# A change to a kernel

A Trainium2 kernel in Tile. Each change is traced through the code before it is run; then its result is given, and at the end why.

## The inputs

From the reference program:

~~~python
D_MODEL = 2048
BATCH = 1
SEQ = 256
DEPTH = 1
CTX_LEN = 256
GRID_W = 64
D_CONV = D_MODEL // 2
CONV_WIDTH = 31
CONV_PAD = (CONV_WIDTH - 1) // 2
D_HGRN = D_MODEL // 2
HGRN_HEAD_DIM = 128
HGRN_HEADS = D_HGRN // HGRN_HEAD_DIM
HGRN_CHUNK = 64
D_FF = 4 * D_MODEL
N_MOD = 6
EPS = 1e-6
D_IN = 5 * D_HGRN + 2 * D_CONV + 2 * D_MODEL
kernel_name = 'hybrid_conformer_hgrn2_diffusion_block'
_drawn_inputs = setup_inputs
def setup_inputs(seed: int = 0) -> dict:
    key = jax.random.key(seed)
    ks = jax.random.split(key, 24)
    f32 = jnp.float32
    def nrm(k, shape, scale):
        return jax.random.normal(k, shape, f32) * scale
    def gain(k, shape):
        return 1.0 + 0.05 * jax.random.normal(k, shape, f32)
    return {
        'x': nrm(ks[0], (BATCH, SEQ, D_MODEL), 1.0),
        'c': nrm(ks[1], (BATCH, D_MODEL), 1.0),
        'ctx': nrm(ks[2], (BATCH, CTX_LEN, D_MODEL), 1.0),
        'c_ctx': nrm(ks[3], (D_MODEL,), 1.0),
        'w_mod': nrm(ks[4], (DEPTH, D_MODEL, N_MOD * D_MODEL), 0.5 * D_MODEL ** -0.5),
        'b_mod': nrm(ks[5], (DEPTH, N_MOD * D_MODEL), 0.02),
        'norm_pre_mix': gain(ks[6], (DEPTH, D_MODEL)),
        'norm_post_mix': gain(ks[7], (DEPTH, D_MODEL)),
        'norm_pre_mlp': gain(ks[8], (DEPTH, D_MODEL)),
        'norm_post_mlp': gain(ks[9], (DEPTH, D_MODEL)),
        'w_in': nrm(ks[10], (DEPTH, D_MODEL, D_IN), D_MODEL ** -0.5),
        'conv_dw_w': nrm(ks[11], (DEPTH, CONV_WIDTH, D_CONV), CONV_WIDTH ** -0.5),
        'conv_dw_b': nrm(ks[12], (DEPTH, D_CONV), 0.02),
        'conv_ln_g': gain(ks[13], (DEPTH, D_CONV)),
        'conv_ln_b': nrm(ks[14], (DEPTH, D_CONV), 0.02),
        'conv_pw_w': nrm(ks[15], (DEPTH, D_CONV, D_MODEL), D_CONV ** -0.5),
        'hgrn_lb_logits': nrm(ks[16], (2, DEPTH + 1, D_HGRN), 0.5),
        'hgrn_norm_g': gain(ks[17], (DEPTH, D_HGRN)),
        'hgrn_out_w': nrm(ks[18], (DEPTH, D_HGRN, D_MODEL), D_HGRN ** -0.5),
        'w_out': nrm(ks[19], (DEPTH, D_MODEL, D_MODEL), D_MODEL ** -0.5),
        'mlp_w1': nrm(ks[20], (DEPTH, D_MODEL, D_FF), D_MODEL ** -0.5),
        'mlp_w2': nrm(ks[21], (DEPTH, D_FF, D_MODEL), D_FF ** -0.5),
    }
def setup_inputs(seed=0):
    import zlib
    import numpy as np
    out = dict(_drawn_inputs(seed))
    spreads = {}
    factors = {'ctx': 5.557,
     'c_ctx': 6.981,
     'norm_pre_mix': 3.022,
     'norm_post_mix': 3.584,
     'norm_pre_mlp': 3.554,
     'norm_post_mlp': 3.82,
     'conv_dw_b': 20.792,
     'conv_ln_g': 23.655,
     'conv_ln_b': 61.48,
     'hgrn_lb_logits': 6.371,
     'hgrn_norm_g': 5.442}
    for name, (base, spread) in spreads.items():
        noise = np.random.default_rng([zlib.crc32(name.encode()), seed]).standard_normal(out[name].shape)
        drawn = base * np.exp(spread * noise) if base else spread * noise
        out[name] = __import__('jax').numpy.asarray(drawn.astype(out[name].dtype))
    for name, factor in factors.items():
        out[name] = (out[name] * factor).astype(out[name].dtype)
    return out
~~~

## The kernel

This version passes the check below. Parts that the changes do not touch are left out, as marked.

~~~python
import collections
from contextlib import ExitStack
import numpy as np
import concourse.bass as bass
import concourse.tile as tile
from concourse import mybir
F32 = mybir.dt.float32
F32R = mybir.dt.float32r
I32 = mybir.dt.int32
U8 = mybir.dt.uint8
AF = mybir.ActivationFunctionType
ALU = mybir.AluOpType
P = 128
T = 256
D = 2048
KT = D // P
DH = 1024
NH = 8
CW = 31
PAD = 15
GW = 64
ROWS = T // GW
# ... lines 23 to 29 stand in the diff
         ("dww", 8 * CW), ("dwb", 8), ("lng", 8), ("lnb", 8), ("lbl", 32), ("hng", 8), ("ident", 128), ("sel", 2)]
_OFF = {}
_o = 0
for _n, _w in _PACK:
# ... lines 34 to 40 stand in the diff
        self.items = []
        self.done = 0
        self.ready = collections.deque()
    def add(self, ap):
        self.items.append((ap, None))
    def add_gemv(self, ap, fn):
        self.items.append((ap, fn))
    def prepare(self):
        ap, fn = self.items[self.done]
# ... lines 50 to 56 stand in the diff
            return
        hi = kn.wp.tile([P, TW], F32R, name="whi", tag="whi", bufs=AHEAD)
        lo = kn.wp.tile([P, TW], F32R, name="wlo", tag="wlo", bufs=AHEAD)
        nc.scalar.activation(out=hi, in_=raw, func=AF.Copy)
        nc.vector.tensor_tensor(lo, raw, hi.bitcast(F32), op=ALU.subtract)
        self.ready.append((hi, lo))
    def next(self):
        while len(self.ready) < AHEAD and self.done < len(self.items):
            self.prepare()
        while self.done < len(self.items) and self.items[self.done][1] is not None:
            self.prepare()
        return self.ready.popleft()
class Kernel:
    def __init__(self, ctx, tc, a, out):
# ... lines 71 to 74 left out
        self.wp = ctx.enter_context(tc.tile_pool(name="wp", bufs=1))
        self.pg = ctx.enter_context(tc.tile_pool(name="pg", bufs=1))
        self.sp = ctx.enter_context(tc.tile_pool(name="sp", bufs=1))
        self.cp = ctx.enter_context(tc.tile_pool(name="cp", bufs=1))
        self.ps = ctx.enter_context(tc.tile_pool(name="ps", bufs=1, space=bass.MemoryType.PSUM))
        self.bg = collections.deque()
        self.credit = 0.0
    def push(self, gen):
        self.bg.append(gen)
        return gen
    def step(self):
# ... lines 86 to 89 left out
    def pump(self, us):
        self.credit = min(self.credit + us, 6.0)
        while self.bg and self.credit > 0:
            self.step()
    def finish(self, gen):
        while gen in self.bg:
            self.step()
        self.credit = max(self.credit, -3.0)
    def page(self, dt, name):
        return self.pg.tile([P, PAGE], dt, name=name, tag="page", bufs=NPAGE)
    def acc(self):
        return self.ps.tile([P, 512], F32, name="acc", tag="acc", bufs=4)
    def misc(self):
# ... lines 103 to 111 stand in the diff
    def pages(self, n, dt, name):
        return [self.page(dt, f"{name}{j}") for j in range(n)]
    def split(self, src, hi, lo):
        self.nc.scalar.activation(out=hi, in_=src, func=AF.Copy)
        self.nc.vector.tensor_tensor(lo, src, hi.bitcast(F32), op=ALU.subtract)
# ... lines 117 to 121 left out
    def blocks(self, n, x, nk, evac, us, group=2):
        for b0 in range(0, n, group):
            acc = self.acc()
            for j in range(group):
                o = acc[:, j * T:(j + 1) * T]
                for h in range(nk // 8):
                    hi, lo = self.stream.next()
                    for k8 in range(8):
                        k = 8 * h + k8
                        s = slice(k8 * P, (k8 + 1) * P)
                        self.mm3(o, (hi[:, s], lo[:, s]), x(k), k == 0, k == nk - 1)
                    if h < nk // 8 - 1 or j < group - 1:
# ... lines 134 to 146 stand in the diff
        v = self.v
        x2, c2 = self.pages(4, F32, "x"), self.pages(4, F32, "ctx")
        for src, dst in (("x", x2), ("ctx", c2)):
            for j in range(4):
                nc.gpsimd.dma_start(dst[j][:, :TW], a[src][:, j * TW:(j + 1) * TW])
        masks = self.cp.tile([P, 7 * P], U8, name="masks")
        mi = self.page(I32, "masks_in")[:, :7 * P]
        nc.gpsimd.dma_start(mi, a["masks"])
        nc.vector.tensor_copy(masks, mi)
        self.masks = masks.rearrange("p (l t) -> p l t", l=7)
        self.ones = self.cp.tile([P, P], F32, name="ones")
        nc.vector.memset(self.ones, 1.0)
        self.mean = self.cp.tile([P, P], F32, name="mean")
# ... lines 160 to 173 stand in the diff
        s4v = s4.rearrange("p (k f) -> p f k", f=4)
        for i in range(2):
            self.split(sc[:, i * 16:(i + 1) * 16], s4v[:, 2 * i, :], s4v[:, 2 * i + 1, :])
        lbl = v["lbl"].rearrange("p (d l h) -> p d l h", d=2, l=2)
        self.lb = self.cp.tile([P, 16], F32, name="lb")
        self.lbm = self.cp.tile([P, 16], F32, name="lbm")
        mx = self.cp.tile([P, 16], F32, name="lb_mx")
        e2 = self.cp.tile([P, 32], F32, name="lb_e")
# ... lines 182 to 184 left out
        for l in range(2):
            nc.vector.tensor_tensor(e2v[:, l], lbl[:, :, l, :], mxv, op=ALU.subtract)
        nc.scalar.activation(out=e2, in_=e2, func=AF.Exp)
        nc.vector.tensor_tensor(mx, e2[:, 0:16], e2[:, 16:32], op=ALU.add)
        nc.vector.reciprocal(out=mx, in_=mx)
# ... lines 190 to 198 stand in the diff
            for _ in range(n):
# ... lines 200 to 227 stand in the diff
            for b in range(32):
                st.add(a["w1"][q * 32 + b])
                if b % 2:
                    gemv(1)
# ... lines 232 to 255 stand in the diff
        Bv = B.rearrange("p (i k) -> p i k", i=2)
        for ch in range(4):
            for which in (1, 0):
                ps = self.misc()
                for kq in range(8):
                    hi, lo = st.next()
                    for k2 in range(2):
                        k = 2 * kq + k2
# ... lines 264 to 268 left out
                nc.scalar.copy(out=row, in_=ps[0:4, :])
                pt = self.misc()
                for j in range(4):
                    nc.tensor.matmul(pt[:, 2 * j:2 * j + 2], row[:, j * P:(j + 1) * P], v["sel"][0:4, :], start=True, stop=True)
                dst = Av if which else Bv
                ks = slice(4 * ch, 4 * ch + 4)
                bm = v["bmod"][:, which * KT + 4 * ch:which * KT + 4 * ch + 4]
                for i in range(2):
# ... lines 277 to 314 stand in the diff
                    hi, lo = st.next()
                    for i, o in ((1, aC), (0, aL)):
                        for k8 in range(8):
                            k = 8 * hf + k8
# ... lines 319 to 389 stand in the diff
        uhv = []
        for u in uh:
            nc.gpsimd.memset(u[:, :2 * ROWS * RW], 0.0)
            uhv += [u[:, j * ROWS * RW:(j + 1) * ROWS * RW].rearrange("p (r w) -> p r w", r=ROWS) for j in range(2)]
        uvv = uv[:, :4 * T].rearrange("p (b t) -> p b t", b=4)
        def ev_cv(b, acc):
            sg = self.at(cgp, b, 2)
            if b < 4:
                for j in range(2):
                    nc.vector.tensor_tensor(uhv[b + j][:, :, PAD:PAD + GW], acc[:, j * T:(j + 1) * T].rearrange("p (r w) -> p r w", r=ROWS),
                                            sg[:, j * T:(j + 1) * T].rearrange("p (r w) -> p r w", r=ROWS), op=ALU.mult)
            else:
                nc.vector.tensor_tensor(uvv[:, b - 4:b - 2, :], acc.rearrange("p (b t) -> p b t", b=2), sg.rearrange("p (b t) -> p b t", b=2), op=ALU.mult)
# ... lines 403 to 432 stand in the diff
            z, y = self.at(gp[0], b, 2), self.at(gp[1], b, 2)
            nc.vector.tensor_tensor(y, acc, y, op=ALU.mult)
            nc.vector.tensor_tensor(z, z, y, op=ALU.add)
            self.split(z, self.at(zh, b, 2), self.at(zl, b, 2))
        rx = lambda k: (self.at(self.rh, k), self.at(self.rl, k))
        self.blocks(16, rx, 8, ev_ho, 1.4)
        xr = self.pages(4, F32, "xr")
# ... lines 440 to 443 left out
        def sum_sq(acc, src, first):
            sq = self.small(512, "sq2")
            nc.scalar.activation(out=sq, in_=src, func=AF.Square)
            if first:
                nc.vector.tensor_copy(acc, sq)
            else:
                nc.vector.tensor_tensor(acc, acc, sq, op=ALU.add)
        def total(acc):
            ms = self.misc()
# ... lines 453 to 459 stand in the diff
            sum_sq(ss, acc, b == 0)
        zx = lambda k: (self.at(zh, k), self.at(zl, k))
        self.blocks(16, zx, KT, ev_wo, 1.4)
        mv = self.modv.rearrange("p (i k) -> p i k", k=KT)
        gag = self.cp.tile([P, KT], F32, name="gag")
        nc.vector.tensor_tensor(gag, mv[:, 2], v["g_qm"], op=ALU.mult)
        A2 = self.cp.tile([P, KT], F32, name="A2")
        nc.vector.scalar_tensor_tensor(A2, mv[:, 4], 1.0, v["g_pl"], op0=ALU.add, op1=ALU.mult)
        rs = total(ss)
# ... lines 469 to 477 left out
        rs = total(ss2)
# ... lines 479 to 490 left out
        def up(q):
            uh_, ul_ = [], []
            hid[q] = (uh_, ul_)
            def ev(b, acc):
                if b % PB == 0:
                    uh_.append(self.page(F32R, "hidh"))
                    ul_.append(self.page(F32R, "hidl"))
                r = self.small(512, "relu")
                nc.scalar.activation(out=r, in_=acc, func=AF.Relu)
                sq = self.small(512, "rsq")
                nc.scalar.activation(out=sq, in_=r, func=AF.Square)
                self.split(sq, self.at(uh_, b, 2), self.at(ul_, b, 2))
            self.blocks(16, h2x, KT, ev, 1.4)
        def down(q):
            uh_, ul_ = hid[q]
            def ev(b, acc):
                y = self.at(y2, b, 2)
                if q == 0:
                    nc.scalar.copy(out=y, in_=acc)
                    return
                nc.vector.tensor_tensor(y, acc, y, op=ALU.add)
                if q == 3:
                    sum_sq(ss3, y, b == 0)
                    for i in range(2):
                        yi = self.at(y2, b + i)
# ... lines 516 to 522 stand in the diff
        rs = total(ss3)
        for b in range(0, KT, 2):
            y = self.at(y2, b, 2)
            nc.vector.tensor_tensor(kt_(y), kt_(y), bc(rs, 2), op=ALU.mult)
            nc.vector.tensor_tensor(y, y, self.at(xr, b, 2), op=ALU.add)
            nc.sync.dma_start(self.out[:, b * T:(b + 2) * T], y)
    def gemv(self, raw, i, k, h):
        nc = self.nc
        if k == 0:
            self.accv = self.page(F32, "gacc")
        acc = self.accv[:, :TW]
        s = self.sc[:, k:k + 1]
        if k == 0:
            nc.vector.tensor_scalar(out=acc, in0=raw, scalar1=s, scalar2=None, op0=ALU.mult)
        else:
            nc.vector.scalar_tensor_tensor(acc, raw, s, acc, op0=ALU.mult, op1=ALU.add)
        if k == KT - 1:
            ps = self.misc()
            for j in range(8):
# ... lines 542 to 677 stand in the diff
        dww = v["dww"].rearrange("p (b w) -> p b w", b=8)
        for b in range(8):
            o = self.at(y, b).rearrange("p (r w) -> p r w", r=ROWS)
            bias = v["dwb"][:, b:b + 1]
            if b < 4:
                nc.vector.tensor_scalar(out=o, in0=uhv[b][:, :, PAD:PAD + GW], scalar1=dww[:, b, PAD:PAD + 1], scalar2=bias, op0=ALU.mult, op1=ALU.add)
# ... lines 684 to 708 left out
        mu = self.small(T, "lnmu")
        nc.scalar.copy(out=mu, in_=m[:, :T])
        for j in range(2):
            nc.vector.tensor_tensor(kt_(y[j]), kt_(y[j]), bc(mu), op=ALU.subtract)
        yield 2.2
        sq = self.pages(2, F32, "lnsq")
        for j in range(2):
# ... lines 716 to 722 stand in the diff
        for b in range(8):
            o = self.at(y, b)
            nc.vector.tensor_scalar(out=o, in0=o, scalar1=v["lng"][:, b:b + 1], scalar2=v["lnb"][:, b:b + 1], op0=ALU.mult, op1=ALU.add)
        yield 1.6
# ... lines 727 to 737 stand in the diff
_IN = [("pack", (P, NPACK), F32), ("x", (P, KT * T), F32), ("ctx", (P, KT * T), F32), ("masks", (P, 7 * P), I32),
       ("wm0", (64, P, TW), F32), ("wm1", (128, P, TW), F32), ("wi0", (16, P, TW), F32), ("wi1", (160, P, TW), F32),
       ("wpw", (16, P, TW), F32), ("who", (16, P, TW), F32), ("wo", (32, P, TW), F32), ("w1", (128, P, TW), F32), ("w2", (128, P, TW), F32)]
def _masks():
# ... lines 742 to 750 stand in the diff
           hgrn_out_w, w_out, mlp_w1, mlp_w2):
    import concourse.bacc as bacc
    from concourse.bass_utils import run_bass_kernel_spmd
    f = lambda v: np.ascontiguousarray(np.asarray(v))
    cols = lambda v: f(v).reshape(-1, P).T
    def cb(w):
        w = f(w)
        kt, n = w.shape[0] // P, w.shape[1] // P
# ... lines 759 to 772 left out
    wm, wi, w2 = f(w_mod)[0], f(w_in)[0], f(mlp_w2)[0]
# ... lines 774 to 797 left out
~~~

## The check

Each version is built for the chip and then run in the instruction-level simulator with its race detector on. The run must end, and the outputs must be finite and agree with the reference within bounds. A version can fail by a data race, a semaphore race, a deadlock, NaN or inf, wrong values, a read of memory that it has not written, or a refusal by the build. The simulator fills memory that was never written with NaN and refuses most reads of bytes that still belong to an earlier tile. Tile gives a tile its slot at its first write; tiles of one tag take their slots in the order in which the code first writes them, while other ready work may be reordered; a deadlock over slots is found when the kernel is built.

## Change 1, to the kernel above

~~~diff
--- before.py
+++ after.py
@@ -23,7 +23,7 @@
 EPS = 1e-6
 TW = 1024
 PAGE = 1032
-NPAGE = 34
+NPAGE = 29
 AHEAD = 3
 PB = 4
 _PACK = [("c", 16), ("cc", 16), ("bmod", 96), ("g_pm", 16), ("g_qm", 16), ("g_pl", 16), ("g_ql", 16),
@@ -34,7 +34,7 @@
     _OFF[_n] = (_o, _w)
     _o += _w
 NPACK = _o
-LEVELS = (128, 64, 32, 16, 8, 4, 2, 1)
+LEVELS = (1, 2, 4, 8, 16, 32, 64)
 class Stream:
     def __init__(self, kn):
         self.kn = kn
@@ -50,7 +50,7 @@
         self.done += 1
         kn = self.kn
         nc = kn.nc
-        raw = kn.wp.tile([P, TW], F32, name="raw", tag="raw", bufs=4)
+        raw = kn.wp.tile([P, TW], F32, name="raw", tag="raw", bufs=5)
         nc.sync.dma_start(raw, ap)
         if fn is not None:
             fn(raw)
@@ -103,9 +103,9 @@
         return self.ps.tile([P, 512], F32, name="misc", tag="misc", bufs=4)
     def small(self, n, name):
         if n <= T:
-            return self.sp.tile([P, T], F32, name=name, tag="t1", bufs=5)[:, :n]
-        if n <= 520:
-            return self.sp.tile([P, 520], F32, name=name, tag="t2", bufs=8)[:, :n]
+            return self.sp.tile([P, T], F32, name=name, tag="t1", bufs=8)[:, :n]
+        if n <= 512:
+            return self.sp.tile([P, 512], F32, name=name, tag="t2", bufs=8)[:, :n]
         return self.page(F32, name)[:, :n]
     def at(self, pages, b, n=1):
         return pages[b // PB][:, (b % PB) * T:(b % PB + n) * T]
@@ -134,13 +134,12 @@
                         self.pump(us)
             evac(b0, acc)
             self.pump(us)
-    def rstd(self, ms, n, out, bufs_scale):
+    def rstd(self, ms, out, scale):
         nc = self.nc
-        nc.scalar.activation(out=out, in_=ms, func=AF.Ln, scale=bufs_scale, bias=self.eps)
-        nc.scalar.activation(out=out, in_=out, func=AF.Exp, scale=-0.5)
+        nc.scalar.activation(out=out, in_=ms, func=AF.Sqrt, scale=scale, bias=self.eps)
+        nc.vector.reciprocal(out=out, in_=out)
     def run(self):
         nc, a = self.nc, self.a
-        nc.scalar.preload_act_table_set("natural_log_exp_and_others")
         pack = self.cp.tile([P, NPACK], F32, name="pack")
         nc.sync.dma_start(pack, a["pack"])
         self.v = {n: pack[:, o:o + w] for n, (o, w) in _OFF.items()}
@@ -160,14 +159,10 @@
         nc.vector.memset(self.mean, 1.0 / DH)
         self.eps = self.cp.tile([P, 1], F32, name="eps")
         nc.vector.memset(self.eps, EPS)
-        self.zero = self.cp.tile([P, T], F32, name="zero")
-        nc.vector.memset(self.zero, 0.0)
         self.modv = self.cp.tile([P, 6 * KT], F32, name="modv")
         cc = pack[:, 0:32]
         sc = self.cp.tile([P, 32], F32, name="silu_c")
-        nc.scalar.activation(out=sc, in_=cc, func=AF.Exp, scale=-1.0)
-        nc.vector.tensor_scalar(out=sc, in0=sc, scalar1=1.0, scalar2=None, op0=ALU.add)
-        nc.vector.reciprocal(out=sc, in_=sc)
+        nc.scalar.activation(out=sc, in_=cc, func=AF.Sigmoid)
         nc.vector.tensor_tensor(sc, sc, cc, op=ALU.mult)
         self.sc = sc
         s4 = self.cp.tile([P, KT * 4], F32R, name="s4")
@@ -190,9 +185,12 @@
         nc.vector.tensor_tensor(self.lb, e2[:, 0:16], mx, op=ALU.mult)
         nc.vector.tensor_scalar(out=self.lbm, in0=self.lb, scalar1=-1.0, scalar2=1.0, op0=ALU.mult, op1=ALU.add)
         st = self.stream = Stream(self)
-        for c in (4, 0, 5, 1, 6, 2, 7, 3):
-            for kq in range(8):
-                st.add(a["wm0"][c * 8 + kq])
+        for c in range(4):
+            for which in (4, 0):
+                for kq in range(8):
+                    st.add(a["wm0"][(which + c) * 8 + kq])
+            for j in range(2):
+                st.add(a["wi0"][2 * c + j])
         gem = [(i, k, h) for i in range(4) for h in range(2) for k in range(KT)]
         gq = collections.deque(gem)
         def gemv(n):
@@ -200,28 +198,35 @@
                 if gq:
                     i, k, h = gq.popleft()
                     st.add_gemv(a["wm1"][(i * KT + k) * 2 + h], lambda raw, i=i, k=k, h=h: self.gemv(raw, i, k, h))
-        for j in range(16):
-            st.add(a["wi0"][j])
         def w_in(b):
             for h in range(2):
                 st.add(a["wi1"][2 * b + h])
-        for h in range(8):
+        def w_forget(h):
             for b in (h, 8 + h):
                 w_in(b)
-                gemv(4)
+                gemv(2)
         for b in range(16, 32):
             w_in(b)
             gemv(1)
-        for b in range(40, 48):
+        for h in range(4):
+            w_forget(h)
+        for j in range(8, 16):
+            st.add(a["wi0"][j])
+            gemv(1)
+        for h in range(4, 8):
+            w_forget(h)
+        for b in [*range(40, 48), *range(32, 40)]:
             w_in(b)
             gemv(1)
-        for b in [*range(32, 40), *range(48, 80)]:
+        for b in range(48, 80):
             w_in(b)
-            if b % 5 < 1:
+            if b % 2 < 1:
                 gemv(1)
         for nm in ("wpw", "who"):
             for b in range(16):
                 st.add(a[nm][b])
+                if b % 4 == 0:
+                    gemv(1)
         for b in range(32):
             st.add(a["wo"][b])
         def w1(q):
@@ -232,24 +237,29 @@
         def w2(q):
             for b in range(32):
                 st.add(a["w2"][q * 32 + b])
-        w1(0); w1(1); w2(0); w1(2); w2(1); w1(3); w2(2); w2(3)
+        for q in range(4):
+            w1(q)
+            w2(q)
         assert not gq
         bc = lambda r, n: r.rearrange("p (o t) -> p o t", o=1).broadcast_to([P, n, T])
         xn = []
         for nm, pg in (("x", x2), ("ctx", c2)):
             ms = self.misc()
-            for k in range(KT):
-                sq = self.small(T, "sq")
-                nc.scalar.activation(out=sq, in_=self.at(pg, k), func=AF.Square)
-                nc.tensor.matmul(ms[:, :T], self.ones, sq, start=(k == 0), stop=(k == KT - 1))
+            for j in range(4):
+                sq = self.page(F32, "sq")
+                nc.scalar.activation(out=sq[:, :TW], in_=pg[j][:, :TW], func=AF.Square)
+                for k in range(PB):
+                    nc.tensor.matmul(ms[:, :T], self.ones, sq[:, k * T:(k + 1) * T], start=(j + k == 0), stop=(j * PB + k == KT - 1))
             rs = self.small(T, "rs")
-            self.rstd(ms[:, :T], T, rs, 1.0 / D)
+            self.rstd(ms[:, :T], rs, 1.0 / D)
             for j in range(4):
                 xv = pg[j][:, :TW].rearrange("p (k t) -> p k t", t=T)
                 nc.vector.tensor_tensor(xv, xv, bc(rs, PB), op=ALU.mult)
             xn.append(pg)
         hh = [self.pages(4, F32R, f"h{i}") for i in range(2)]
         hl = [self.pages(4, F32R, f"l{i}") for i in range(2)]
+        def hx(i):
+            return lambda k: (self.at(hh[i], k), self.at(hl[i], k))
         A = self.cp.tile([P, 2 * KT], F32, name="A")
         Av = A.rearrange("p (i k) -> p i k", i=2)
         B = self.cp.tile([P, 2 * KT], F32, name="B")
@@ -277,38 +287,38 @@
                     nc.vector.tensor_tensor(dst[:, i, ks], pt[:, 0:8].rearrange("p (j i) -> p i j", i=2)[:, i], bm, op=ALU.add)
                     if which:
                         nc.vector.scalar_tensor_tensor(dst[:, i, ks], dst[:, i, ks], 1.0, v["g_pm"][:, ks], op0=ALU.add, op1=ALU.mult)
-            for i in (1, 0):
+            for i in (0, 1):
                 for k in range(4 * ch, 4 * ch + 4):
                     s = self.at(xn[i], k)
                     nc.vector.tensor_scalar(out=s, in0=s, scalar1=Av[:, i, k:k + 1], scalar2=Bv[:, i, k:k + 1], op0=ALU.mult, op1=ALU.add)
                 self.split(xn[i][ch][:, :TW], hh[i][ch][:, :TW], hl[i][ch][:, :TW])
-        def hx(i):
-            return lambda k: (self.at(hh[i], k), self.at(hl[i], k))
-        hlat, hctx = hx(0), hx(1)
-        self.vp = [self.pages(2, F32, f"v{i}") for i in range(2)]
-        for ch in range(2):
-            accs = [self.acc() for _ in range(4)]
-            for kq in range(8):
-                hi, lo = st.next()
-                for k2 in range(2):
-                    k = 2 * kq + k2
-                    s = slice(k2 * 512, (k2 + 1) * 512)
-                    for i in range(2):
-                        xh, xl = hx(i)(k)
-                        for tb in range(2):
-                            ts_ = slice(tb * P, (tb + 1) * P)
-                            o = accs[2 * i + tb]
-                            nc.tensor.matmul(o, xh[:, ts_], hi[:, s], start=(k == 0), stop=False)
-                            nc.tensor.matmul(o, xh[:, ts_], lo[:, s], start=False, stop=False)
-                            nc.tensor.matmul(o, xl[:, ts_], hi[:, s], start=False, stop=(k == KT - 1))
-                self.pump(3.0)
-            for i in range(2):
-                for tb in range(2):
-                    nc.scalar.copy(out=self.vp[i][tb][:, ch * 512:ch * 512 + 512], in_=accs[2 * i + tb])
-        self.pk = [None] * 4
-        self.S = self.pages(2, F32, "S")
-        gates = []
+            if ch == 0:
+                values = self.values(0, hx)
+            next(values)
+        self.hx = hx
+        hlat = hx(0)
+        for _ in values:
+            pass
+        self.qp = self.pages(2, F32, "q")
+        self.sg = self.pages(2, F32, "silu_g")
+        def ev_q(b, acc):
+            sg = self.small(512, "sg")
+            nc.scalar.activation(out=sg, in_=acc, func=AF.Sigmoid)
+            nc.vector.scalar_tensor_tensor(self.at(self.qp, b, 2), acc, P ** -0.5, sg, op0=ALU.mult, op1=ALU.mult)
+        def ev_g(b, acc):
+            sg = self.small(512, "sg")
+            nc.scalar.activation(out=sg, in_=acc, func=AF.Sigmoid)
+            for j in range(2):
+                s = slice(j * T, (j + 1) * T)
+                nc.vector.scalar_tensor_tensor(self.at(self.sg, b + j), acc[:, s], v["hng"][:, b + j:b + j + 1], sg[:, s], op0=ALU.mult, op1=ALU.mult)
+        self.blocks(8, hlat, KT, ev_q, 1.4)
+        self.blocks(8, hlat, KT, ev_g, 1.4)
+        self.on = []
+        heads = []
         for h in range(NH):
+            if h == 4:
+                for _ in self.values(1, hx):
+                    self.pump(3.0)
             aL, aC = self.acc(), self.acc()
             for d in range(2):
                 for hf in range(2):
@@ -319,71 +329,20 @@
                             s = slice(k8 * P, (k8 + 1) * P)
                             self.mm3(o[:, d * T:(d + 1) * T], (hi[:, s], lo[:, s]), hx(i)(k), k == 0, k == KT - 1)
                     if (d, hf) != (1, 1):
-                        self.pump(2.6)
-            e = self.small(4 * T, "fg")
-            ev = e.rearrange("p (d i t) -> p d i t", d=2, i=2)
-            for i, o in ((1, aC), (0, aL)):
-                nc.scalar.activation(out=ev[:, :, i, :], in_=o.rearrange("p (d t) -> p d t", d=2), func=AF.Exp, scale=-1.0)
-            gates.append(self.push(self.forget(h, e)))
-            self.pump(2.6)
-        self.qp = self.pages(2, F32, "q")
-        qg = []
-        def silu_from(acc, dst, fin):
-            raw = self.small(512, "sraw")
-            e = self.small(512, "sexp")
-            nc.scalar.activation(out=e, in_=acc, func=AF.Exp, scale=-1.0)
-            nc.scalar.copy(out=raw, in_=acc)
-            nc.vector.tensor_scalar(out=e, in0=e, scalar1=1.0, scalar2=None, op0=ALU.add)
-            yield 0.4
-            nc.vector.reciprocal(out=e, in_=e)
-            yield 3.3
-            fin(raw, e)
-            yield 0.7
-        def ev_q(b, acc):
-            dst = self.at(self.qp, b, 2)
-            g = silu_from(acc, dst, lambda raw, e: nc.vector.scalar_tensor_tensor(dst, raw, P ** -0.5, e, op0=ALU.mult, op1=ALU.mult))
-            next(g)
-            qg.append(self.push(g))
-        self.blocks(8, hlat, KT, ev_q, 1.4)
-        for g in gates:
-            self.finish(g)
-        self.sg = self.pages(2, F32, "silu_g")
-        self.rh, self.rl = [], []
-        for g in qg:
-            self.finish(g)
-        hgen = [self.heads(hp) for hp in range(4)]
-        self.hq = collections.deque(hgen)
-        def ev_g(b, acc):
-            dst = self.at(self.sg, b, 2)
-            def fin(raw, e):
-                for j in range(2):
-                    s = slice(j * T, (j + 1) * T)
-                    nc.vector.scalar_tensor_tensor(dst[:, s], raw[:, s], v["hng"][:, b + j:b + j + 1], e[:, s], op0=ALU.mult, op1=ALU.mult)
-            g = silu_from(acc, dst, fin)
-            next(g)
-            self.bg.appendleft(g)
-            sgg.append(g)
-        sgg = []
-        for g in hgen[:2]:
-            self.push(g)
-        self.blocks(8, hlat, KT, ev_g, 1.4)
-        for g in hgen[2:]:
-            self.push(g)
+                        self.pump(2.9)
+            e = self.page(F32, "fg")
+            nc.scalar.activation(out=e[:, T:3 * T], in_=aL, func=AF.Sigmoid)
+            nc.scalar.activation(out=e[:, :TW].rearrange("p (i t) -> p i t", t=T)[:, 0::3, :], in_=aC.rearrange("p (d t) -> p d t", d=2), func=AF.Sigmoid)
+            heads.append(self.push(self.head(h, e, self.vp)))
+            if h > 2:
+                self.finish(heads[h - 3])
+            self.pump(2.9)
+        for j in range(2):
+            heads.append(self.push(self.readout(j)))
         cgp = self.pages(2, F32, "cg")
-        cgg = []
         def ev_cg(b, acc):
-            dst = self.at(cgp, b, 2)
-            nc.scalar.activation(out=dst, in_=acc, func=AF.Exp, scale=-1.0)
-            def g():
-                nc.vector.tensor_scalar(out=dst, in0=dst, scalar1=1.0, scalar2=None, op0=ALU.add)
-                nc.vector.reciprocal(out=dst, in_=dst)
-                yield 3.7
-            gg = g()
-            self.bg.appendleft(gg)
-            cgg.append(gg)
+            nc.scalar.activation(out=self.at(cgp, b, 2), in_=acc, func=AF.Sigmoid)
         self.blocks(8, hlat, KT, ev_cg, 1.4)
-        for g in cgg:
-            self.finish(g)
         uh = self.pages(2, F32, "uh")
         uv = self.page(F32, "uv")
         RW = GW + 2 * PAD
@@ -403,30 +362,21 @@
         self.blocks(8, hlat, KT, ev_cv, 1.4)
         conv = self.push(self.conv(uhv, uvv))
         gp = [[], []]
-        gate = [[], []]
         def ev_gate(i):
             def ev(b, acc):
                 if b % PB == 0:
                     gp[i].append(self.page(F32, "gate"))
-                dst = self.at(gp[i], b, 2)
-                nc.scalar.activation(out=dst, in_=acc, func=AF.Exp, scale=-1.0)
-                def g():
-                    nc.vector.tensor_scalar(out=dst, in0=dst, scalar1=1.0, scalar2=None, op0=ALU.add)
-                    nc.vector.reciprocal(out=dst, in_=dst)
-                    yield 3.7
-                gate[i].append(self.push(g()))
+                nc.scalar.activation(out=self.at(gp[i], b, 2), in_=acc, func=AF.Sigmoid)
             return ev
         self.blocks(16, hlat, KT, ev_gate(0), 1.4)
         self.blocks(16, hlat, KT, ev_gate(1), 1.4)
         self.finish(conv)
-        for g in gate[0]:
-            self.finish(g)
         def ev_pw(b, acc):
             z = self.at(gp[0], b, 2)
             nc.vector.tensor_tensor(z, acc, z, op=ALU.mult)
         cx = lambda k: (self.at(self.ch, k), self.at(self.cl, k))
         self.blocks(16, cx, 8, ev_pw, 1.4)
-        for g in hgen + gate[1]:
+        for g in heads:
             self.finish(g)
         zh, zl = self.pages(4, F32R, "zh"), self.pages(4, F32R, "zl")
         def ev_ho(b, acc):
@@ -453,7 +403,7 @@
             for j in range(2):
                 nc.tensor.matmul(ms[:, :T], self.ones, acc[:, j * T:(j + 1) * T], start=(j == 0), stop=(j == 1))
             r = self.small(T, "rs")
-            self.rstd(ms[:, :T], T, r, 1.0 / D)
+            self.rstd(ms[:, :T], r, 1.0 / D)
             return r
         def ev_wo(b, acc):
             nc.scalar.copy(out=self.at(yp, b, 2), in_=acc)
@@ -516,7 +466,10 @@
                         nc.vector.tensor_scalar(out=yi, in0=yi, scalar1=gag2[:, b + i:b + i + 1], scalar2=None, op0=ALU.mult)
             ux = lambda k: (self.at(uh_, k), self.at(ul_, k))
             self.blocks(16, ux, KT, ev, 1.4)
-        up(0); up(1); down(0); up(2); down(1); up(3); down(2)
+        for q in range(3):
+            up(q)
+            down(q)
+        up(3)
         gag2 = self.cp.tile([P, KT], F32, name="gag2")
         nc.vector.tensor_tensor(gag2, mv[:, 5], v["g_ql"], op=ALU.mult)
         down(3)
@@ -542,136 +495,127 @@
                 nc.tensor.matmul(ps[:, j:j + 1], acc[:, j * P:(j + 1) * P], self.ones[:, 0:1], start=True, stop=True)
             o = (2 + i) * KT + 8 * h
             nc.vector.tensor_tensor(self.modv[:, o:o + 8], ps[:, 0:8], self.v["bmod"][:, o:o + 8], op=ALU.add)
-    def forget(self, h, e):
+    def values(self, ch, hx):
         nc = self.nc
-        hp, hi = h // 2, h % 2
-        if self.pk[hp] is None:
-            self.pk[hp] = (self.page(F32, f"sum{hp}"), self.page(F32, f"k{hp}"))
-            nc.vector.memset(self.pk[hp][0][:, :4 * 257].rearrange("p (j t) -> p j t", j=4)[:, :, 0:1], 0.0)
-        pv, kv = self.pkv(hp)
-        ev = e.rearrange("p (d i t) -> p d i t", d=2, i=2)
-        nc.vector.tensor_scalar(out=e, in0=e, scalar1=1.0, scalar2=None, op0=ALU.add)
-        yield 0.6
+        accs = [self.acc() for _ in range(4)]
+        for kq in range(8):
+            hi, lo = self.stream.next()
+            for k2 in range(2):
+                k = 2 * kq + k2
+                s = slice(k2 * 512, (k2 + 1) * 512)
+                for i in range(2):
+                    xh, xl = hx(i)(k)
+                    for tb in range(2):
+                        ts_ = slice(tb * P, (tb + 1) * P)
+                        o = accs[2 * i + tb]
+                        nc.tensor.matmul(o, xh[:, ts_], hi[:, s], start=(k == 0), stop=False)
+                        nc.tensor.matmul(o, xh[:, ts_], lo[:, s], start=False, stop=False)
+                        nc.tensor.matmul(o, xl[:, ts_], hi[:, s], start=False, stop=(k == KT - 1))
+            if kq % 2:
+                if kq == 7:
+                    self.vp = self.pages(2, F32, f"v{ch}")
+                    for i in range(2):
+                        for tb in range(2):
+                            nc.scalar.copy(out=self.vp[i][:, tb * 512:(tb + 1) * 512], in_=accs[2 * i + tb])
+                yield
+    def head(self, h, e, vp):
+        nc = self.nc
+        ev = e[:, :TW].rearrange("p (i t) -> p i t", t=T)
         for d in range(2):
-            s = e[:, d * 512:(d + 1) * 512]
-            nc.vector.reciprocal(out=s, in_=s)
-            yield 3.3
+            s = e[:, 2 * d * T:2 * (d + 1) * T]
             nc.vector.tensor_scalar(out=s, in0=s, scalar1=self.lbm[:, 8 * d + h:8 * d + h + 1], scalar2=self.lb[:, 8 * d + h:8 * d + h + 1],
                                     op0=ALU.mult, op1=ALU.add)
-            yield 0.4
-        lf = self.small(4 * T, "lf")
-        lfv = lf.rearrange("p (d i t) -> p d i t", d=2, i=2)
-        nc.scalar.activation(out=lf, in_=e, func=AF.Ln)
-        kc = self.small(2 * T, "kc")
-        kcv = kc.rearrange("p (d t) -> p d t", d=2)
-        nc.scalar.activation(out=kcv, in_=ev[:, :, 1, :], func=AF.Copy, scale=-1.0, bias=1.0)
-        nc.scalar.activation(out=kv[:, :, hi, :], in_=ev[:, :, 0, :], func=AF.Copy, scale=-1.0, bias=1.0)
-        pc = self.small(2 * 257, "pc")
-        pcv = pc.rearrange("p (d t) -> p d t", d=2)
-        nc.vector.memset(pcv[:, :, 0:1], 0.0)
-        for d in range(2):
-            nc.vector.tensor_tensor_scan(pcv[:, d, 1:257], lfv[:, d, 1, :], self.zero, 0.0, op0=ALU.add, op1=ALU.add)
-            nc.vector.tensor_tensor_scan(pv[:, d, hi, 1:257], lfv[:, d, 0, :], self.zero, 0.0, op0=ALU.add, op1=ALU.add)
-            yield 1.2
-        ec = self.small(2 * T, "ec")
-        nc.scalar.activation(out=ec[:, 0:T], in_=pcv[:, 0, 1:257], func=AF.Exp, scale=-1.0, bias=pcv[:, 0, 256:257])
-        nc.scalar.activation(out=ec[:, T:2 * T], in_=pcv[:, 1, 0:256], func=AF.Exp)
-        nc.vector.tensor_tensor(ec, ec, kc, op=ALU.mult)
+        yield 0.7
+        x6 = self.sp.tile([P, 6 * T], F32, name="x6", tag="x6", bufs=2)
+        nc.scalar.activation(out=x6[:, 0:2 * T], in_=e[:, 0:2 * T], func=AF.Copy, scale=-1.0, bias=1.0)
+        nc.scalar.activation(out=x6[:, 4 * T:6 * T], in_=e[:, 2 * T:4 * T], func=AF.Copy, scale=-1.0, bias=1.0)
+        q = self.at(self.qp, h)
+        nc.vector.tensor_tensor(x6[:, 2 * T:4 * T].rearrange("p (i t) -> p i t", t=T), ev[:, 2:0:-1, :],
+                                q.rearrange("p (o t) -> p o t", o=1).broadcast_to([P, 2, T]), op=ALU.mult)
+        ks = self.small(T, "ksum")
+        nc.vector.tensor_tensor(ks, x6[:, T:2 * T], x6[:, 4 * T:5 * T], op=ALU.add)
+        yield 1.0
+        sc = self.small(512, "sc")
+        sc4 = sc.rearrange("p (c t) -> p c t", c=4)
+        def halves(o, step, n, m):
+            return bass.AP(x6.tensor, x6.offset + o, [x6.ap[0], [2 * m, n // (2 * m)], [step + m, 2], [1, m]])
+        for n, m in enumerate((0, 1, 2, 4, 8, 16, 32, 64, 128)):
+            ps = self.misc()
+            if 0 < m < 128:
+                left = self.small(T, "left")
+                nc.scalar.copy(out=left.rearrange("p (n s m) -> p n s m", s=2, m=m), in_=halves(T, 3 * T, T, m))
+            for b in range(2):
+                if m == 0:
+                    w, r = ks[:, b * P:(b + 1) * P], q[:, b * P:(b + 1) * P]
+                elif m < 128:
+                    w, r = left[:, b * P:(b + 1) * P], halves(2 * T + b * P, T, P, m)
+                else:
+                    w = x6[:, T:T + P] if b == 0 else x6[:, 4 * T + P:5 * T]
+                    r = x6[:, 3 * T + P:4 * T] if b == 0 else x6[:, 2 * T:2 * T + P]
+                nc.tensor.matmul(ps[:, b * P:(b + 1) * P], w, r, start=True, stop=True)
+            pv = ps[:, :T].rearrange("p (b t) -> p b t", b=2)
+            if m == 0:
+                nc.scalar.copy(out=sc4[:, 0::3, :], in_=pv)
+            elif m == 128:
+                nc.scalar.copy(out=sc4[:, 1:3, :], in_=pv)
+            else:
+                nc.vector.copy_predicated(sc4[:, 0::3, :], self.masks[:, n - 1:n, :].broadcast_to([P, 2, P]), pv)
+            if m == 0:
+                yield 0.1
+                continue
+            lo = x6[:, 0:3 * T].rearrange("p (n w) -> p n w", w=2 * m)[:, :, 0:m]
+            hi = x6[:, 3 * T:6 * T].rearrange("p (n w) -> p n w", w=2 * m)[:, :, m:2 * m]
+            d = e[:, 0:4 * T].rearrange("p (n w) -> p n w", w=2 * m)
+            nb = 3 * T // (2 * m)
+            no = T // (2 * m)
+            nc.vector.tensor_tensor(lo, lo, d[:, 0:nb, m:m + 1].broadcast_to([P, nb, m]), op=ALU.mult)
+            nc.vector.tensor_tensor(hi, hi, d[:, no:no + nb, 0:1].broadcast_to([P, nb, m]), op=ALU.mult)
+            if m < 128:
+                nc.vector.tensor_tensor(d[:, :, 0:1], d[:, :, 0:1], d[:, :, m:m + 1], op=ALU.mult)
+            yield 1.6
         pt = self.misc()
-        for j in range(4):
-            nc.tensor.transpose(out=pt[:, j * P:(j + 1) * P], in_=ec[:, j * P:(j + 1) * P], identity=self.v["ident"])
-        kt = self.small(2 * T, "kt")
+        for j, o in enumerate((0, P, 5 * T, 5 * T + P)):
+            nc.tensor.transpose(out=pt[:, j * P:(j + 1) * P], in_=x6[:, o:o + P], identity=self.v["ident"])
+        kt = self.small(512, "kt")
         nc.scalar.copy(out=kt, in_=pt)
+        c = (h % 4) * P
         ps = self.misc()
         for d in range(2):
             for tb in range(2):
                 nc.tensor.matmul(ps[:, d * P:(d + 1) * P], kt[:, (2 * d + tb) * P:(2 * d + tb + 1) * P],
-                                 self.vp[1][tb][:, h * P:(h + 1) * P], start=(tb == 0), stop=(tb == 1))
-        nc.scalar.copy(out=self.at(self.S, h), in_=ps[:, 0:2 * P])
-        yield 0.6
-    def pkv(self, hp):
-        s, k = self.pk[hp]
-        return (s[:, :4 * 257].rearrange("p (d h t) -> p d h t", d=2, h=2),
-                k[:, :4 * T].rearrange("p (d h t) -> p d h t", d=2, h=2))
-    def heads(self, hp):
+                                 vp[1][:, tb * 512 + c:tb * 512 + c + P], start=(tb == 0), stop=(tb == 1))
+        st = self.small(T, "state")
+        nc.scalar.copy(out=st, in_=ps[:, 0:T])
+        yield 0.1
+        po = self.misc()
+        o = po[:, :T]
+        for d in range(2):
+            nc.tensor.matmul(o, st[:, d * P:(d + 1) * P], x6[:, (3 - d) * T:(4 - d) * T], start=(d == 0), stop=False)
+        for sb in range(2):
+            nc.tensor.matmul(o, vp[0][:, sb * 512 + c:sb * 512 + c + P], sc[:, sb * T:(sb + 1) * T], start=False, stop=(sb == 1))
+        if h % PB == 0:
+            self.on.append(self.page(F32, "o"))
+        nc.scalar.copy(out=self.at(self.on, h), in_=o)
+        yield 0.1
+    def readout(self, j):
         nc = self.nc
-        pv, kv = self.pkv(hp)
-        q = self.at(self.qp, 2 * hp, 2)
-        sc = self.small(4 * 512 // 2, "sc")
-        sc4 = sc.rearrange("p (h c t) -> p h c t", h=2, c=4)
-        for m in LEVELS:
-            x = self.small(4 * T, "lr")
-            xv = x.rearrange("p (w h n s m) -> p w h n s m", w=2, h=2, s=2, m=m)
-            n = T // (2 * m)
-            lo0 = pv[:, :, :, 0:256].rearrange("p d h (n s m) -> p d h n s m", s=2, m=m)
-            hi1 = pv[:, :, :, 1:257].rearrange("p d h (n s m) -> p d h n s m", s=2, m=m)
-            bnd = [lo0[:, d, :, :, 1, 0:1].broadcast_to([P, 2, n, m]) for d in range(2)]
-            nc.vector.tensor_tensor(xv[:, 0, :, :, 0, :], bnd[0], hi1[:, 0, :, :, 0, :], op=ALU.subtract)
-            nc.vector.tensor_tensor(xv[:, 0, :, :, 1, :], lo0[:, 1, :, :, 1, :], bnd[1], op=ALU.subtract)
-            nc.vector.tensor_tensor(xv[:, 1, :, :, 0, :], bnd[1], lo0[:, 1, :, :, 0, :], op=ALU.subtract)
-            nc.vector.tensor_tensor(xv[:, 1, :, :, 1, :], hi1[:, 0, :, :, 1, :], bnd[0], op=ALU.subtract)
-            yield 1.4
-            nc.scalar.activation(out=x, in_=x, func=AF.Exp)
-            kn = kv.rearrange("p d h (n s m) -> p d h n s m", s=2, m=m)
-            for s in range(2):
-                nc.vector.tensor_tensor(xv[:, 0, :, :, s, :], xv[:, 0, :, :, s, :], kn[:, s, :, :, s, :], op=ALU.mult)
-            nc.vector.tensor_tensor(x[:, 512:], x[:, 512:], q, op=ALU.mult)
-            yield 1.3
-            self.scores(x[:, :512], x[:, 512:], sc4, m)
-            yield 0.6
-        ksum = self.small(512, "ksum")
-        ksv = ksum.rearrange("p (h t) -> p h t", h=2)
-        nc.vector.tensor_tensor(ksv, kv[:, 0], kv[:, 1], op=ALU.add)
-        self.scores(ksum, q, sc4, 0)
-        qe = self.small(4 * T, "qe")
-        qv = qe.rearrange("p (d h t) -> p d h t", d=2, h=2)
-        nc.scalar.activation(out=qv[:, 0], in_=pv[:, 0, :, 1:257], func=AF.Exp)
-        for h in range(2):
-            nc.scalar.activation(out=qv[:, 1, h, :], in_=pv[:, 1, h, 0:256], func=AF.Exp, scale=-1.0, bias=pv[:, 1, h, 256:257])
-        for d in range(2):
-            nc.vector.tensor_tensor(qe[:, d * 512:(d + 1) * 512], qe[:, d * 512:(d + 1) * 512], q, op=ALU.mult)
-        yield 2.4
-        po = self.misc()
-        for h in range(2):
-            hd = 2 * hp + h
-            o = po[:, h * T:(h + 1) * T]
-            for d in range(2):
-                nc.tensor.matmul(o, self.at(self.S, hd)[:, d * P:(d + 1) * P], qv[:, d, h, :], start=(d == 0), stop=False)
-            for sb in range(2):
-                nc.tensor.matmul(o, self.vp[0][sb][:, hd * P:(hd + 1) * P], sc[:, h * 512 + sb * 256:h * 512 + (sb + 1) * 256],
-                                 start=False, stop=(sb == 1))
-        sq = self.small(512, "sq2")
-        nc.scalar.activation(out=sq, in_=po, func=AF.Square)
-        ms = self.misc()
-        nc.tensor.matmul(ms, self.ones, sq, start=True, stop=True)
-        rs = self.small(512, "rs2")
-        self.rstd(ms, 512, rs, 1.0 / P)
-        nc.vector.tensor_tensor(rs, po, rs, op=ALU.mult)
-        nc.vector.tensor_tensor(rs, rs, self.at(self.sg, 2 * hp, 2), op=ALU.mult)
-        yield 1.3
-        if hp % 2 == 0:
-            self.rh.append(self.page(F32R, "rh"))
-            self.rl.append(self.page(F32R, "rl"))
-        self.split(rs, self.at(self.rh, 2 * hp, 2), self.at(self.rl, 2 * hp, 2))
-        yield 0.6
-    def scores(self, left, right, sc4, m):
-        nc = self.nc
-        ps = self.misc()
-        for h in range(2):
-            for b in range(2):
-                tb = 1 - b if m == 128 else b
-                nc.tensor.matmul(ps[:, (2 * h + b) * P:(2 * h + b + 1) * P], left[:, h * T + b * P:h * T + (b + 1) * P],
-                                 right[:, h * T + tb * P:h * T + (tb + 1) * P], start=True, stop=True)
-        pv = ps.rearrange("p (h b t) -> p h b t", h=2, b=2)
-        if m == 128:
-            nc.scalar.copy(out=sc4[:, :, 1:3, :], in_=pv)
-        elif m == 64:
-            nc.scalar.copy(out=sc4[:, :, 0::3, :], in_=pv)
-        else:
-            l = {32: 0, 16: 1, 8: 2, 4: 3, 2: 4, 1: 5, 0: 6}[m]
-            for h in range(2):
-                mk = self.masks[:, l:l + 1, :].broadcast_to([P, 2, P])
-                nc.vector.copy_predicated(sc4[:, h, 0::3, :], mk, pv[:, h])
+        o, ms = self.on[j][:, :TW], self.page(F32, "oms")[:, :TW]
+        nc.scalar.activation(out=ms, in_=o, func=AF.Square)
+        for i in range(2):
+            s = ms[:, i * 512:(i + 1) * 512]
+            ps = self.misc()
+            nc.tensor.matmul(ps, self.ones, s, start=True, stop=True)
+            nc.scalar.activation(out=s, in_=ps, func=AF.Sqrt, scale=1.0 / P, bias=self.eps)
+            nc.vector.reciprocal(out=s, in_=s)
+            yield 3.3
+        nc.vector.tensor_tensor(o, o, ms, op=ALU.mult)
+        yield 1.1
+        nc.vector.tensor_tensor(o, o, self.sg[j][:, :TW], op=ALU.mult)
+        yield 1.1
+        if j == 0:
+            self.rh, self.rl = self.pages(2, F32R, "rh"), self.pages(2, F32R, "rl")
+        self.split(o, self.rh[j][:, :TW], self.rl[j][:, :TW])
+        yield 1.1
     def conv(self, uhv, uvv):
         nc, v = self.nc, self.v
         y = self.pages(2, F32, "conv")
@@ -716,7 +660,7 @@
             nc.scalar.activation(out=sq[j][:, :TW], in_=y[j][:, :TW], func=AF.Square)
         m = mean(sq)
         yield 2.2
-        self.rstd(m[:, :T], T, mu, 1.0)
+        self.rstd(m[:, :T], mu, 1.0)
         for j in range(2):
             nc.vector.tensor_tensor(kt_(y[j]), kt_(y[j]), bc(mu), op=ALU.mult)
         yield 2.2
@@ -727,11 +671,7 @@
         self.ch, self.cl = self.pages(2, F32R, "convh"), self.pages(2, F32R, "convl")
         for b in range(0, 8, 2):
             o, e = self.at(y, b, 2), self.at(sq, b, 2)
-            nc.vector.tensor_scalar(out=e, in0=o, scalar1=-80.0, scalar2=None, op0=ALU.max)
-            nc.scalar.activation(out=e, in_=e, func=AF.Exp, scale=-1.0)
-            nc.vector.tensor_scalar(out=e, in0=e, scalar1=1.0, scalar2=None, op0=ALU.add)
-            nc.vector.reciprocal(out=e, in_=e)
-            yield 3.7
+            nc.scalar.activation(out=e, in_=o, func=AF.Sigmoid)
             nc.vector.tensor_tensor(o, o, e, op=ALU.mult)
             self.split(o, self.at(self.ch, b, 2), self.at(self.cl, b, 2))
             yield 1.2
@@ -742,9 +682,8 @@
     i = np.arange(P)
     s, t = i[:, None], i[None, :]
     out = []
-    for m in LEVELS[2:]:
+    for m in LEVELS:
         out.append((s // (2 * m) == t // (2 * m)) & (s // m != t // m))
-    out.append(s == t)
     return np.concatenate([o.astype(np.int32) for o in out], axis=1)
 def kernel(x, c, ctx, c_ctx, w_mod, b_mod, norm_pre_mix, norm_post_mix, norm_pre_mlp, norm_post_mlp,
            w_in, conv_dw_w, conv_dw_b, conv_ln_g, conv_ln_b, conv_pw_w, hgrn_lb_logits, hgrn_norm_g,
~~~

### Trace

1. Hunks in order.
 - NPAGE 34→29; LEVELS reversed, 128 dropped; raw bufs 4→5.
 - small(): t1 5→8 slots, t2 width 520→512.
 - rstd: Ln/Exp → Sqrt plus reciprocal; preload and `zero` removed; silu_c by Sigmoid.
 - Stream order: wm0 mixed with wi0, gemv counts, w1/w2 alternated.
 - Norm sums through page "sq"; `hx` moved up; `values` interleaved with the modulation loop.
 - q and g moved before the heads; `head` replaces `forget`/`heads`/`scores`; `readout` added.
 - cg, gates and the conv silu by Sigmoid; up/down order; masks without the diagonal.

2. Stream order. Per c: 8 of chunk 4+c, 8 of chunk c, 2 of wi0. The consumer, per ch: `for which in (1, 0)` takes 8 each, then `next(values)` takes kq=2ch and 2ch+1, since it yields `if kq % 2`. At ch=0 this uses k=0..3, at ch=3 k=12..15, exactly the h pages split in that ch. After ch=3 the generator sits at its last yield and the `for _ in values: pass` drains it without taking a tile. Next come blocks 16..31 (q, g), forget 0..3, wi0 8..15, forget 4..7, 40..47 (cg), 32..39 (cv), 48..79. The consumer order is the same.

3. gemv totals: 16 (b 16..31) + 16 + 8 + 16 + 16 + 16 (even b of 48..79) + 8 (wpw, who) = 96, so i=0,1,2 are complete before wo. A2 reads mv[:,4], which is i=2: written in time. i=3 needs 32 more; w1(0) and w1(1) give 16 each. gag2 reads mv[:,5] after up(3). `assert not gq` holds.

4. PSUM. Does `values(0)` starve something by holding four acc slots through the modulation loop? That loop uses only `misc`. `values(1)` pumps heads, which also use only `misc`; aL/aC of head 3 were already evacuated into e. Within a head each ps is consumed before its yield. Start flags: each accs tile owns a bank and starts at k==0. aL's d=0 group is finished before d=1 starts in the same bank, and the Trainium skill's PSUM page says a start clears status bits, not data, so the finished columns stay. In po the second group of operands continues one group (start at d==0, stop at sb==1).

5. SBUF. Pages 140352→119712 B; raw +4096; t1 +3072; t2 16640→16384; x6 2·6144=+12288; zero −1024. Net −20640+4096+3072−256+12288−1024 = −2464 B. The total shrinks from a version that fits.

6. Page slots: can 29 deadlock? Before the heads: hh/hl 16, vp 2, q 2, sg 2, gacc 1 = 23. Credit has saturated at 6.0 while bg was empty. One head yields 0.7+1.0+0.1+8·1.6+0.1+0.1 = 14.8, against 4·2.9=11.6 per h. The body of step() is left out; the names suggest it runs bg[0] and subtracts its yield.
 - h=0: pump from 6.0, three levels done, credit −0.6. h=1: levels finish, head 0 ends in the last pump, head 1 starts. h=2: head 1 reaches level 8. h=3: head 1 ends, head 2 has six levels done.
 - h=4: `values(1)` pumps 3.0 four times. By the allocation of v1 at kq==7, head 2 has ended. Live: 16+q2+sg2+vp4+gacc1+on1+e3 = 27. Head 3 ends before e4 is allocated, freeing the old vp.
 - h=7: h16+q2+sg2+vp2+gacc1+on2+e two = 27. The 29 slots are enough.

7. Later pages. cg/cv: hlat 8, cg 2, uh 2, uv 1, on 2, sg 2, oms 1, rh/rl 4, gacc 1 = 23. Heads' backlog is about 38 µs against 44.8 pumped, so it is over near the gates. Gates with conv: hlat 8, gp 8, rh/rl 4, y 2, gacc 1 = 23, plus uh/uv 3 = 26, or, after the taps, lnsq 2 and convh/convl 4 = 29. That is exactly the ring, with no excess; part of conv is left out. MLP: xr 4, h2 8, y2 4, one hid 8, gacc 1 = 25, since down(q) now precedes up(q+1).

8. Head layout. e holds slots ctx f0, lat f0, lat f1, ctx f1: `e[:, T:3 * T]` from aL, `0::3` from aC (slots 0 and 3). The lbm/lb scaling with d covers slots 0–1 and 2–3. x6: k ctx d0, k lat d0, q·f1, q·f0, k lat d1, k ctx d1; all six T-blocks are written before `ks` or any halves read. `ev[:, 2:0:-1, :]` gives slots 2 then 1, matching 2T and 3T.

9. Doubling run by hand. m=1: lo takes lower halves of x6[0:3T] times e[0:3T] at index 1; hi takes upper halves of x6[3T:6T] times e[T:4T] at index 0 (no=128, nb=384). Forward k gains the factors after it, forward q those before it, the backward pair the mirror. Then d index 0 becomes the product of the pair. m=64: w=128, nb=6, no=2. m=128: nb=3, no=1, index 128 holds the upper product; d is not updated and not read again. Factors are products below one, so no overflow.

10. Is `halves` in range and right? Lower element at o+2m·n, upper at o+2m·n+step+m. left, o=T, step=3T: k d0 at T.., k d1 at 4T+m..; maximum below 5T. right, o=2T+bP, step=T: q·f1 and q·f0. For s lower, t upper this pairs kd0 with q·f0: correct. Dim 0 is x6.ap[0], so partitions come from dim 0 as the SBUF page of the Trainium skill requires. The moving operand has three free dims of product 128 against a 2-D output of 128; element counts agree. Whether the builder compares shapes more strictly is not shown.

11. Masks. Seven levels fill the 7·P host array; n−1 runs 0..6 for m=1..64. m=0 writes both diagonal blocks whole, each off-diagonal entry belongs to one level and is overwritten, m=128 writes c=1 and c=2. So sc is fully written before po reads it, and the diagonal keeps ks·q.

12. State and readout. Transposes take 0, P, 5T, 5T+P: the context keys of d=0 and d=1; kt index 2d+tb agrees. vp columns tb·512+(h%4)·P match the copies in values, and vp is bound when the head is created, so heads 1–3 keep the old pages. (3−d)T selects q·f0 then q·f1. readout runs after all heads in the queue, so on[j] exists; rh and rl are made at j==0, and `for g in heads: self.finish(g)` precedes rx.

13. Engines. scalar_tensor_tensor in ev_q and ev_g has one PSUM tensor input (acc) and one in SBUF. Sqrt followed by VectorE reciprocal is the form the ScalarE page of the Trainium skill recommends. mixed Sigmoid/Sqrt use costs table switches only. No direct Reciprocal activation appears.

14. Weighing. No fault was found. The riskiest access is the hand-built x6 pattern, closed by its bounds T..5T and the order of the x6 writes before it; the next is the page ring at exactly 29, closed by the count in step 7. Residual doubt is a builder refusal of the negative slice or of the multi-dimensional moving operand. The forecast is a pass.

Verdict before the run: it passes the check (chance of passing: 77 in 100).

### Result

The version passed the check.

## Why change 1 passed

A near version deadlocked:

~~~text
DeadlockException: Deadlock detected!
Tile y21_10805 (needed by I-13336, InstTensorCopy from kernel.py::449) is waiting for a slot of tag 'page' of pool 'pg' (bufs=29); all of that tag's slots are held by h2h0_10748, h2h1_10749, h2h2_10750, h2h3_10751, h2l0_10752, h2l1_10753, h2l2_10754, h2l3_10755, hidh_10936, hidh_11204, hidh_11472, hidh_11740, hidh_12019, hidh_12287, hidh_12555, hidh_12823, hidl_10937, hidl_11205, hidl_11473, hidl_11741, hidl_12020, hidl_12288, hidl_12556, hidl_12824, xr0_9666, xr1_9667, xr2_9668, xr3_9669, y20_10804.
[cut]
~~~

From that version to this one (the hunks that bear on the fault; 5 others are left out):

~~~diff
--- before.py
+++ after.py
@@ -232,5 +238,7 @@
             for b in range(32):
                 st.add(a["w2"][q * 32 + b])
-        w1(0); w1(1); w2(0); w1(2); w2(1); w1(3); w2(2); w2(3)
+        for q in range(4):
+            w1(q)
+            w2(q)
         assert not gq
         bc = lambda r, n: r.rearrange("p (o t) -> p o t", o=1).broadcast_to([P, n, T])
@@ -457,5 +467,8 @@
             ux = lambda k: (self.at(uh_, k), self.at(ul_, k))
             self.blocks(16, ux, KT, ev, 1.4)
-        up(0); up(1); down(0); up(2); down(1); up(3); down(2)
+        for q in range(3):
+            up(q)
+            down(q)
+        up(3)
         gag2 = self.cp.tile([P, KT], F32, name="gag2")
         nc.vector.tensor_tensor(gag2, mv[:, 5], v["g_ql"], op=ALU.mult)
~~~

The place where the near version broke is the MLP's use of the 29 slots of tag `page`. The near version kept `up(0); up(1); down(0)`. Two hidden sets (8 `hidh`, 8 `hidl`), 8 `h2` pages, 4 `xr` pages and `y20` make 16 + 8 + 4 + 1 = 29, the holders in the message.

The second output page, `y21`, is first written by the copy in `down(0)` (I-13336). Every block of `down(0)` reads all 16 k tiles, so the first hidden set cannot be freed until its last block, and that block lies beyond the one waiting for `y21`. `xr`, `h2` and the second hidden set are needed later still.

The version that passes runs `up(q)` then `down(q)`, and the stream gives `w1(q)`, `w2(q)` in the same order. At `down(0)` the demand is 8 hidden + 8 h2 + 4 xr + 4 y2 = 24, with at most one gemv page on top. A later `up` may wait for a slot, but the `down` before it already owns its four y2 pages. The old kernel had the same interleaving with `NPAGE = 34`, and 16 + 8 + 4 + 4 = 32 fitted. The rule, that a tile takes a slot at its first write and tiles of a tag are written in code order, comes from the stated check and the message.

On a chip. No chip run of this version is shown, and a pass in the simulator leaves that open.

The trace in hindsight. The forecast was right. Step 7 decided it: "one hid 8, gacc 1 = 25, since down(q) now precedes up(q+1)" is the count and the line that the near version lacked. One statement in step 13 is false: for `Rsqrt` the ScalarE page of the Trainium skill gives VectorE's reciprocal followed by a `Sqrt` ACTIVATE, while `rstd` runs `Sqrt` first and the reciprocal after it. The order in the code still avoids the `Rsqrt` and `Reciprocal` activations, and the values passed. The counts hold: the 96 gemvs, the −2464 bytes, the 14.8 per head and the 38 µs backlog all recount. Step 6 rested on the unprinted body of `step`, and step 7 on partly unprinted conv code. Step 14 ranked the x6 pattern above the page ring, although the ring was what broke nearby. The pass settles both builder doubts there, the negative slice and the multi-dimensional moving operand.

To carry over. When a change shrinks a shared page ring, recount the live pages at each phase in code order, above all where two producers run before the first consumer, and check that the consumer's own output pages still fit before it can free its inputs.
